# A change to a kernel

A Trainium2 kernel in raw Bass. Each change is traced through the code before it is run; then its result is given, and at the end why.

## The inputs

From the reference program:

~~~python
D_MODEL = 2048
BATCH = 1
SEQ = 256
DEPTH = 1
DEC_BATCH = 8
DEC_SEQ = 8
PAST_LEN = 2048
PAGE_SIZE = 128
RWKV_WIDTH = D_MODEL // 2
HEAD_DIM = 64
N_HEADS = RWKV_WIDTH // HEAD_DIM
POOL_WIDTH = D_MODEL // 2
POOL_WINDOWS = (2, 4, 8, 16)
N_POOL_GROUPS = len(POOL_WINDOWS)
POOL_GROUP = POOL_WIDTH // N_POOL_GROUPS
POOL_BUF = max(POOL_WINDOWS) - 1
PLE_DIM = 256
DECAY_RANK = max(32, int(round(1.8 * D_MODEL ** 0.5 / 32)) * 32)
AAA_RANK = max(32, int(round(1.8 * D_MODEL ** 0.5 / 32)) * 32)
MV_RANK = max(32, int(round(1.3 * D_MODEL ** 0.5 / 32)) * 32)
N_BRANCH = 2
IN_COLS = 4 * RWKV_WIDTH + 2 * POOL_WIDTH + N_BRANCH * D_MODEL
RMS_EPS = 1e-6
GN_EPS = 64e-5
DECAY_SCALE = 0.606531
kernel_name = "rwkv7_pool_gated_hybrid_step"
_drawn_inputs = setup_inputs
def setup_inputs(seed: int = 0) -> dict:
    key = jax.random.key(seed)
    ks = iter(jax.random.split(key, 48))
    nrm = lambda shape, s: jax.random.normal(next(ks), shape, jnp.float32) * s
    uni = lambda shape: jax.random.uniform(next(ks), shape, jnp.float32)
    L, R, P, D = DEPTH, RWKV_WIDTH, POOL_WIDTH, D_MODEL
    return {
        "x_prompt": nrm((BATCH, SEQ, D), 1.0),
        "x_sample": nrm((DEC_BATCH, DEC_SEQ, D), 1.0),
        "state_wkv": nrm((L, DEC_BATCH, N_HEADS, HEAD_DIM, HEAD_DIM), 0.3),
        "state_shift": nrm((L, DEC_BATCH, D), 1.0),
        "state_pool": nrm((L, DEC_BATCH, POOL_BUF, P), 1.0),
        "p_prompt": nrm((L, BATCH, SEQ, PLE_DIM), 1.0),
        "p_sample": nrm((L, DEC_BATCH, DEC_SEQ, PLE_DIM), 1.0),
        "norm_pre": 1.0 + nrm((L, D), 0.05),
        "norm_post": 1.0 + nrm((L, D), 0.05),
        "w_in": nrm((L, D, IN_COLS), D ** -0.5),
        "mu_rkv": uni((L, 3, R)),
        "mu_lora": uni((L, 3, D)),
        "w0": nrm((L, R), 1.0),
        "w1": nrm((L, D, DECAY_RANK), D ** -0.5),
        "w2": nrm((L, DECAY_RANK, R), 0.5 * DECAY_RANK ** -0.5),
        "a0": nrm((L, R), 0.1),
        "a1": nrm((L, D, AAA_RANK), D ** -0.5),
        "a2": nrm((L, AAA_RANK, R), 0.5 * AAA_RANK ** -0.5),
        "v0": nrm((L - 1, R), 0.1),
        "v1": nrm((L - 1, D, MV_RANK), D ** -0.5),
        "v2": nrm((L - 1, MV_RANK, R), 0.5 * MV_RANK ** -0.5),
        "k_k": 0.85 + nrm((L, R), 0.05),
        "k_a": 1.0 + nrm((L, R), 0.05),
        "r_k": nrm((L, R), 0.1),
        "ln_w": 1.0 + nrm((L, R), 0.05),
        "ln_b": nrm((L, R), 0.01),
        "pool_w": nrm((L, N_POOL_GROUPS, POOL_GROUP, POOL_GROUP), POOL_GROUP ** -0.5),
        "pool_scale": 1.0 + nrm((L, P), 0.05),
        "w_branch": nrm((L, N_BRANCH, R, D), R ** -0.5),
        "w_out": nrm((L, D, D), D ** -0.5),
        "w_ple": nrm((L, PLE_DIM, D), PLE_DIM ** -0.5),
        "w_ple_gate": nrm((L, D, D), D ** -0.5),
    }
def setup_inputs(seed=0):
    import zlib
    import numpy as np
    out = dict(_drawn_inputs(seed))
    spreads = {}
    factors = {'k_k': 19.081, 'ln_b': 21.841, 'pool_scale': 2.856, 'ln_w': 4.417}
    for name, (base, spread) in spreads.items():
        noise = np.random.default_rng([zlib.crc32(name.encode()), seed]).standard_normal(out[name].shape)
        drawn = base * np.exp(spread * noise) if base else spread * noise
        out[name] = __import__('jax').numpy.asarray(drawn.astype(out[name].dtype))
    for name, factor in factors.items():
        out[name] = (out[name] * factor).astype(out[name].dtype)
    return out
~~~

## The kernel

This version passes the check below. Parts that the changes do not touch are left out, as marked.

~~~python
from contextlib import ExitStack
import numpy as np
import concourse.bass as bass
from concourse import mybir
F32 = mybir.dt.float32
F32R = mybir.dt.float32r
BF16 = mybir.dt.bfloat16
ALU = mybir.AluOpType
ACT = mybir.ActivationFunctionType
ds = bass.ds
P = 128
D = 2048
# ... lines 13 to 15 left out
HD = 64
# ... lines 17 to 19 left out
T = TP + NB * TB
# ... lines 21 to 23 left out
G = T // C
# ... lines 25 to 59 left out
MU_R, MU_K, MU_V, W0, A0, K_K, K_A, R_K, LN_W, LN_B, OM_R, OM_K, OM_V, OM_KA = range(14)
NPAR, NROW = 14, 10
# ... lines 62 to 64 left out
CF = {}
CM = {}
def _columns(table, *widths):
    at = 0
    for name, width in widths:
# ... lines 70 to 76 stand in the diff
def shape_constants():
    f = np.zeros((P, N_CF), np.float32)
    p = np.arange(P)
    head, row = p // HD, p % HD
    def put(table, arr, name, value):
        a, b = table[name]
        arr[:, a:b] = value.reshape(P, b - a)
    put(CF, f, "ident", np.eye(P))
    put(CF, f, "istk", (row[:, None] == np.arange(HD)[None]))
    same = head[:, None] == head[None]
# ... lines 87 to 92 stand in the diff
    put(CF, f, "batch", (row // TB)[:, None] == np.arange(NB)[None])
    put(CF, f, "eps", np.broadcast_to(np.array([RMS_EPS, GN_EPS]), (P, 2)))
    put(CF, f, "count", np.broadcast_to(np.array([[1.0 / min(t + 1, w) for t in range(16)] for w in WINDOWS]), (P, 4, 16)))
    put(CF, f, "upper", (row % OCT < 4) * 1.0)
    put(CF, f, "lowers", (row % OCT >= 4) * 1.0)
    put(CF, f, "unit", (row % 4)[:, None] == np.arange(4)[None])
    put(CF, f, "octs", (row // OCT)[:, None] == np.arange(C // OCT)[None])
    m = np.zeros((P, N_CM), np.float32)
    s, t = row[:, None, None], np.arange(C)[None, None, :]
    g = np.arange(G)[None, :, None]
    seq = (g < GP) | (s // TB == t // TB)
    put(CM, m, "incl", (s <= t) & seq)
    def level(b):
        inside = (s // (2 * b) == t // (2 * b)) & ((s // b) % 2 == 0) & ((t // b) % 2 == 1)
        return np.broadcast_to(inside, (P, GP, C))
    put(CM, m, "inner", (s // OCT == t // OCT) & (s < t) & seq)
# ... lines 109 to 111 left out
    def diagonal(x):
        x = np.broadcast_to(x, (P, G, C))[:, :, None, :] & (head[:, None, None, None] == np.arange(2)[None, None, :, None])
        return x
    put(CM, m, "strict", diagonal((s < t) & seq))
    put(CM, m, "lower", diagonal((s > t) & seq))
    return f, m
def build(nc, x_prompt, x_sample, state_wkv, state_shift, state_pool, p_prompt, p_sample, norm_pre, norm_post,
# ... lines 119 to 121 left out
    with ExitStack() as ctx:
        base = (nc.sbuf_base + 31) // 32 * 32
        used = {}
        def at(word, name, shape, dt=F32):
            size = int(np.prod(shape[1:])) * (2 if dt == BF16 else 4)
            used[name] = (word, word + (size + 3) // 4)
            return nc.alloc_sbuf_tensor_at(name, list(shape), dt, offset=base + 4 * word)
        class Region:
            def __init__(self, start):
                self.next = start
            def take(self, name, shape, dt=F32):
                t = at(self.next, name, shape, dt)
                self.next = (used[name][1] + 7) // 8 * 8
                return t
# ... lines 136 to 141 stand in the diff
        hl = fixed.take("hl", [P, KT * TS], F32R)
        wraw = fixed.take("wraw", [P, SLOTS, KC * P])
        wh = fixed.take("wh", [P, SLOTS, KC * P], F32R)
        wl = fixed.take("wl", [P, SLOTS, KC * P], F32R)
        ya_start = fixed.next
        yf = fixed.take("yf", [P, PAIRS * T])
        gp = fixed.take("gp", [P, 8, T])
        t1 = fixed.take("t1", [RANK, T])
        la = fixed.take("la", [RANK, T])
        arena = fixed.next
        r1 = Region(arena)
        zsh = r1.take("zsh", [P, T])
        kS = r1.take("kS", [P, T])
        rS = r1.take("rS", [P, T])
        vS = r1.take("vS", [P, T])
        gS = r1.take("gS", [P, T])
        cur_p = r1.take("cur_p", [P, NPAR])
        cur_m = r1.take("cur_m", [P, NPAR])
# ... lines 160 to 164 left out
        dh = at(used["xt"][0], "dh", [P, KT * T])
        ht = r0.take("ht", [P, 2, D])
        xw = at(used["ht"][0], "xw", [P, 4, T])
# ... lines 168 to 172 left out
        lw1 = at(ya_start, "lw1", [P, KT, RANK])
        la1 = at(used["lw1"][1], "la1", [P, KT, RANK])
        junk = at(used["la1"][1], "junk", [P, D])
        assert used["junk"][1] <= used["gp"][1]
# ... lines 177 to 192 left out
        sq = r1.take("sq", [P, T])
# ... lines 194 to 196 left out
        cl = r1.take("cl", [P, T])
        rn = r1.take("rn", [P, T])
        pd = r1.take("pd", [P, T])
        pi = r1.take("pi", [P, T])
        kf = r1.take("kf", [P, T])
        bv = r1.take("bv", [P, T])
        kkn = r1.take("kkn", [P, T])
# ... lines 204 to 207 left out
        ARB = r1.take("ARB", [P, G, C])
        ARK = r1.take("ARK", [P, G, C])
# ... lines 210 to 216 left out
        tails = r1.take("tails", [P, 2, C])
        xpB = at(used["sq"][0], "xpB", [P, NB, C])
        xpK = r1.take("xpK", [P, NB, C])
        so = r1.take("so", [P, NB, C])
# ... lines 221 to 227 stand in the diff
        rows2 = scratch.take("rows2", [P, G, 2, 4])
        quad = scratch.take("quad", [P, G, 4])
        cross = scratch.take("cross", [P, G, 4])
        half_way = scratch.take("half_way", [P, G, 4])
        octo = scratch.take("octo", [P, G, OCT])
        rows4 = scratch.take("rows4", [P, G, 4, 4])
        assert scratch.next <= used["rn"][1]
        parts = at(used["cl"][0], "parts", [P, G, 5, 4])
        rows4b = at(used["parts"][1] + 4, "rows4b", [P, G, 4, 4])
        assert used["rows4b"][1] <= used["cl"][1]
        uS = r1.take("uS", [P, 8, T])
        r2 = Region(used["gS"][1])
# ... lines 240 to 244 left out
        utok = at(used["spt"][0], "utok", [NB * TB + BUF, R])
# ... lines 246 to 251 left out
        ue1 = at(used["ybh"][0], "ue1", [P, 2, EXT])
        ue2 = at((used["ue1"][1] + 7) // 8 * 8, "ue2", [P, 2, EXT])
        assert used["ue2"][1] <= used["ybh"][1]
        ues = (ue, ue1, ue2, ue)
        ytmp = at(used["t1"][0], "ytmp", [P, 2, T])
        mh = at(ya_start, "mh", [P, KT * T], F32R)
        r3 = Region(used["gt"][1])
        ml = r3.take("ml", [P, KT * T], F32R)
        ga = r3.take("ga", [P, 2, T])
        assert r3.next <= used["yah"][0] and r2.next <= used["uS"][0]
        r4 = Region(used["uS"][0])
# ... lines 263 to 266 left out
        o2 = at(used["ybh"][0], "o2", [P, KT * T])
# ... lines 268 to 272 left out
        emb = at(used["ml"][0], "emb", [P, EMB, T])
        wple0 = r4.take("wple0", [P, 7, 2 * P])
        wple1 = at(used["cm"][0], "wple1", [P, 5, 2 * P])
        wple2 = at(used["t1"][0], "wple2", [P, 2, 2 * P])
        assert used["wple1"][1] <= used["cm"][1] and used["wple2"][1] <= used["la"][1]
# ... lines 278 to 283 left out
        assert r5.next <= used["gt"][1]
        g3 = ga
        ytk = at(ya_start, "ytk", [P, 2, 3 * P])
        xt2 = at(used["hh"][0], "xt2", [P, 3, D])
        pt = at(used["xt2"][1], "pt", [P, 3, PLE])
        x1h = at(used["hh"][0], "x1h", [P, KT * T], F32R)
        x1l = at(used["hl"][0], "x1l", [P, KT * T], F32R)
        end = max(b for _, b in used.values())
        room = (nc.sbuf_usable_end if not callable(nc.sbuf_usable_end) else nc.sbuf_usable_end())
        assert base + 4 * end <= room, (base + 4 * end, room)
        assert used["S0n"][0] >= used["xw"][1] and used["S0n"][1] <= used["hT"][0]
        assert used["pt"][1] <= used["hl"][1] and used["la1"][1] <= used["gp"][1]
        acc = [ctx.enter_context(nc.psum_tensor(f"acc{i}", [P, 512], F32)) for i in range(2)]
        B01, B23, B45 = [ctx.enter_context(nc.psum_tensor(f"wide{i}", [P, 1024], F32)) for i in range(3)]
        B = [w[:, 512 * i:512 * (i + 1)] for w in (B01, B23, B45) for i in range(2)]
        sems = {}
        for name in """y_out0 y_out1 root_table lo_ready x_in0 x_in1 x_in2 eout sout const_in rows_in rows2_in lora_in map_in filled
            last_done rows_out cur_p_ready lw2_in s0_in s0d_ready par_done xw_ready xw_used cur_m_ready acc_free vbd_ready
# ... lines 302 to 310 stand in the diff
            s_ps xpb_ready mean_ps mixed pyb_ps ybl_ready mb_ready ml_ready o2_ready x1l_ready g3m yo_ready raw0 raw1
            raw2 raw3 dve_step waits""".split():
            sems[name] = ctx.enter_context(nc.semaphore(name))
        s = sems
        def cfs(name):
            a, b = CF[name]
            return cf[:, a:b]
        def cms(name):
            a, b = CM[name]
            return cm[:, a:b]
        ident, istk, ones2, mean2, meand = [cfs(n) for n in ("ident", "istk", "ones2", "mean2", "meand")]
        def half(q):
            return slice(HD * q, HD * q + HD)
        def grp(t):
            return t[:, :].rearrange("p (g c) -> p g c", g=G)
        def flat(t, g):
            return t[:, g].rearrange("p h c -> p (h c)")
        def tok(g):
# ... lines 329 to 337 left out
        def _(sp):
# ... lines 339 to 351 left out
            sp.dma_start(cf[:, 0:N_CF_FIRST], const_f[:, 0:N_CF_FIRST]).then_inc(s["const_in"], 16)
# ... lines 353 to 407 left out
        def _(pool):
# ... lines 409 to 434 left out
            pool.dma_start(cf[:, N_CF_FIRST:N_CF], const_f[:, N_CF_FIRST:N_CF]).then_inc(s["map_in"], 16)
            pool.dma_start(cm[:, :], const_m).then_inc(s["map_in"], 16)
# ... lines 437 to 451 left out
            pool.wait_ge(s["map_in"], 32)
            def mix(r):
# ... lines 454 to 461 left out
                gp_.tensor_scalar(kf[:, :], aS[:, :], cur_m[:, K_A:K_A + 1], cur_m[:, OM_KA:OM_KA + 1],
                                  ALU.mult, ALU.add).then_inc(s["kf_ready"], 1)
                wait_alone("kf_ready", r * 2 + 1)
                gp_.tensor_tensor(kf[:, :], kf[:, :], kS[:, :], ALU.mult).then_inc(s["kf_ready"], 1)
# ... lines 466 to 468 left out
                gp_.tensor_tensor(aS[:, :], aS[:, :], pi[:, :], ALU.mult).then_inc(s["api_ready"], 1)
# ... lines 470 to 500 left out
            with pool.Fori(1, PAIRS) as q:
# ... lines 502 to 507 left out
                wait_alone("s0t_ready", q * 2)
# ... lines 509 to 514 left out
            pool.wait_ge(s["y_done"], PAIRS)
# ... lines 516 to 525 left out
            pool.dma_start(pw[:, :, :], pool_w[0].rearrange("g (k p) n -> p (g k) n", p=P)).then_inc(s["map_in"], 16)
# ... lines 527 to 543 left out
            for m in range(EMB):
                pool.dma_start(embedding_weights(m).rearrange("p (k n) -> p k n", k=2),
                               wple_v[:, :, m * P:(m + 1) * P]).then_inc(s["map_in"], 16)
        @block.scalar
        def _(act):
            A = nc.scalar
            def split_hi(count, j, rounds):
# ... lines 551 to 554 left out
                A.copy(wh[:, slot, :], wraw[:, slot, :]).then_inc(s["hi_ready"], 1)
# ... lines 556 to 558 left out
            def evac_mixed(mu, bank, used_chunks, last):
# ... lines 560 to 566 left out
                A.mul(zb[:, :, 0], bank[:, T:TS], m).then_inc(s["zsh_ready"], 1)
# ... lines 568 to 576 left out
            for t in range(3):
                n = P if t < 2 else NB * TB
                act.wait_ge(s[f"x_in{t}"], 16 if t < 2 else 32)
                A.activation(junk[0:n, :], xt[0:n, t, :], ACT.Square, accum_out=stat[0:n, t:t + 1]).then_inc(s["x_stat"], 1)
                act.wait_ge(s["x_stat"], 2 * t + 2)
                A.activation(stat[0:n, t:t + 1], stat[0:n, t:t + 1], ACT.Sqrt, scale=1.0 / D,
                             bias=cfs("eps")[0:n, 0:1]).then_inc(s["x_stat"], 1)
            for j in range(2):
                split_hi(0, j, 0)
            for c in range(4):
                act.wait_ge(s["hT_done"], 8 + 2 * (c + 1))
                A.copy(hh[:, 4 * c * TS:4 * (c + 1) * TS], hT[:, 4 * c * TS:4 * (c + 1) * TS]).then_inc(s["hh_done"], 1)
# ... lines 589 to 594 left out
            for j in range(CH_FIRST):
                if j + AHEAD >= SLOTS:
                    ahead(0, 0, j)
                if j == 2:
                    act.wait_ge(s["dh_done"], 4)
                    act.wait_ge(s["last_ps"], 2)
                    A.copy(hlastT[:, 0:P], B[4][0:72, 0:P]).then_inc(s["last_done"], 1)
                    A.copy(hlastT[:, P:2 * P], B[5][0:72, 0:P]).then_inc(s["last_done"], 1)
                if j % 2 == 1 and j < 7:
# ... lines 604 to 611 left out
                    A.mul(zsh[:, 1:TP], bank[:, 0:TP - 1], m)
                    zb = zsh[:, TP:T].rearrange("p (b t) -> p b t", t=TB)
                    A.mul(zb[:, :, 1:TB], bank[:, TP:T].rearrange("p (b t) -> p b t", t=TB)[:, :, 0:TB - 1], m)
                    A.mul(zb[:, :, 0], bank[:, T:TS], m).then_inc(s["zsh_ready"], 1)
# ... lines 616 to 621 stand in the diff
                def out(n):
                    tile_out(q, n)
# ... lines 624 to 629 stand in the diff
                A.activation(sg[:, :], gS[:, :], ACT.Sigmoid).then_inc(s["sg_ready"], 1)
                act.wait_ge(s["kk_max"], r + 1)
                A.activation(rn[:, :], rn[:, :], ACT.Sqrt).then_inc(s["kk_norm"], 1)
                act.wait_ge(s["cum_ready"], r + 1)
                A.activation(pi[:, :], cl[:, :], ACT.Exp, scale=DECAY).then_inc(s["exp_ready"], 1)
                A.activation(pd[:, :], cl[:, :], ACT.Exp, scale=-DECAY).then_inc(s["exp_ready"], 1)
                act.wait_ge(s["cumx_ready"], r + 1)
                A.activation(pm[:, :], pm[:, :], ACT.Exp, scale=-DECAY).then_inc(s["exp_ready"], 1)
                go(1)
                act.wait_ge(s["vt_ps"], r + 1)
                A.copy(VtBD[:, :, :, :].rearrange("p g h c -> p (g h c)"), B45[:, 0:2 * T])
                for h in range(2):
                    A.copy(Vs[half(h)], B45[half(h), 0:2 * T].rearrange("p (g h c) -> p g h c", g=G, h=2)[:, :, h, :]
                           ).then_inc(s["vs_ready"], 1)
                act.wait_ge(s["ah_ready"], r + 1)
                for h in range(2):
                    A.copy(aBD[half(h), :, h, :], ar[half(h), 0, :].rearrange("p (g c) -> p g c", g=G))
                act.wait_ge(s["bh_ready"], r + 1)
                for h in range(2):
                    A.copy(bBD[half(h), :, h, :], grp(bU)[half(h)]).then_inc(s["bbd_ready"], 1)
# ... lines 650 to 652 left out
                act.wait_ge(s["z_ps"], r + 1)
                zp = B45.rearrange("p (b n) -> p b n", b=NB)
                A.copy(Zs[:, 1, :].rearrange("p (b t) -> p b t", t=TB), zp[:, :, TB:2 * TB])
                A.copy(S0D[:, :, :], zp[:, :, 2 * TB:2 * TB + C]).then_inc(s["s0d_ready"], 1)
                for h in range(2):
                    A.copy(ZaBD[half(h), h, :].rearrange("p (b t) -> p b t", t=TB), zp[half(h), :, 0:TB]
                           ).then_inc(s["zabd_ready"], 1)
                out(1)
                act.wait_ge(s["bt_ps"], r + 1)
                A.copy(BtBD[:, :, :, :].rearrange("p g h c -> p (g h c)"), B45[:, 0:2 * TP])
                act.wait_ge(s["kt_ps"], r + 1)
                A.copy(KtBD[:, :, :, :].rearrange("p g h c -> p (g h c)"), B23[:, 0:2 * TP])
# ... lines 665 to 669 left out
                for h in range(2):
                    A.copy(YBD[half(h), :, h, :], Y[half(h)]).then_inc(s["ybd_ready"], 1)
                act.wait_ge(s["tail_ps"], r + 1)
                for h in range(2):
                    A.copy(tails[half(h)], B[5][half(h), 0:4 * C].rearrange("p (n h c) -> p n h c", n=2, h=2)[:, :, h, :]
                           ).then_inc(s["tails_ready"], 1)
                for g in range(GP):
                    if g:
                        act.wait_ge(s["s_ready"], r * GP + g)
                        A.mul(Sd[:, :], Ss[:, g - 1, :], pd[:, C * g + C - 1:C * g + C]).then_inc(s["sd_ready"], 1)
# ... lines 680 to 682 left out
                for h in range(2):
                    A.copy(UBD[half(h), :, h, :], Us[half(h)]).then_inc(s["ubd_ready"], 1)
                act.wait_ge(s["s_ready"], r * GP + GP)
                for h in range(2):
                    A.copy(SBD[half(h), 0:GP - 1, h, :], Ss[half(h), 0:GP - 1, :]).then_inc(s["sbd_ready"], 1)
                for h in range(2):
# ... lines 689 to 699 stand in the diff
                act.wait_ge(s["chunk_used"], q * CH_STEP + (BASE_STEP + 12))
                A.activation(gsig[:, :], acc[1][:, 0:T], ACT.Sigmoid).then_inc(s["gsig_ready"], 1)
            with act.Fori(1, PAIRS) as q:
                mix(q - 1, q)
# ... lines 704 to 706 left out
            def high_y(m):
                act.wait_ge(s["yb_ready"], m + 1)
                A.copy(ybh[:, m * T:(m + 1) * T], ytmp[:, m % 2, :]).then_inc(s["yb_done"], 1)
            early(0)
            act.wait_ge(s["y_done"], PAIRS)
            A.copy(yah[:, :], yf[:, :]).then_inc(s["yah_ready"], 1)
# ... lines 713 to 718 left out
            for j in range(2, 10):
# ... lines 720 to 724 left out
                if j == 3:
                    act.wait_ge(s["utok_ps"], 4)
                    for n in range(2):
                        A.copy(utok[:, 512 * n:512 * (n + 1)], B[4 + n][0:NB * TB + BUF, :]).then_inc(s["utok_ev"], 1)
# ... lines 729 to 735 left out
            for i in range(EARLY):
# ... lines 737 to 739 left out
                A.copy(mh[:, T * i:T * (i + 1)], mm_[:, i % 2, :]).then_inc(s["mh_ready"], 1)
            with act.Fori(EARLY // 2, KT // 2) as n:
                for m in range(2):
# ... lines 743 to 754 left out
                    A.copy(mh[:, ds(n * (2 * T) + m * T, T)], mm_[:, m, :]).then_inc(s["mh_ready"], 1)
            def square_tile(n, m):
# ... lines 757 to 760 left out
                A.activation(sqo[:, m, :], acc[m][:, 0:T], ACT.Square).then_inc(s["so_ready"], 1)
            def turned_tile(u):
                if u < KT:
                    act.wait_ge(s["xT_ps"], u + 1)
                    A.copy(xT[:, T * u:T * (u + 1)], B[u % 4][:, 0:T]).then_inc(s["xT_ready"], 1)
                else:
                    act.wait_ge(s["pT_ps"], u - KT + 1)
                    A.copy(pT[:, u - KT, :], B[4 + u - KT][:, 0:T]).then_inc(s["xT_ready"], 1)
            act.wait_ge(s["chunk_used"], BASE_OUT)
            act.wait_ge(s["ml_ready"], KT)
            A.activation(sqo[:, 0, 0:1], cfs("eps")[:, 0:1], ACT.Sqrt).then_inc(s["root_table"], 1)
# ... lines 772 to 783 left out
            A.activation(sacc[:, :], B[5][:, 0:T], ACT.Sqrt, bias=cfs("eps")[:, 0:1]).then_inc(s["srt"], 1)
            def embedding_out(i):
                act.wait_ge(s["ple_ps"], i + 1)
                A.copy(emb[:, i, :], B[i % 4][:, 0:T]).then_inc(s["emb_done"], 1)
            for i in range(FRONT - 3):
                embedding_out(i)
            for k in range(0, KT, 2):
                act.wait_ge(s["x1b"], k // 2 + 1)
                A.copy(x1h[:, T * k:T * (k + 2)], xT[:, T * k:T * (k + 2)]).then_inc(s["x1h_ready"], 1)
# ... lines 793 to 809 left out
            def token_tile(i, m, stored=None):
# ... lines 811 to 813 left out
                A.copy(ytk[:, m, 0:2 * P], B[2 + m][:, 0:2 * P]).then_inc(s["ytk_ready"], 1)
                A.copy(ytk[0:NB * TB, m, 2 * P:3 * P], B[2 + m][0:NB * TB, 2 * P:3 * P]).then_inc(s["ytk_ready"], 1)
# ... lines 816 to 834 left out
        def _(dve):
# ... lines 836 to 843 left out
            def tile_out(q, n):
# ... lines 845 to 850 left out
                if n < 3 and not (isinstance(q, int) and q == PAIRS):
                    dve.wait_ge(s["zsh_ready"], q * 3 + n + 1)
                    V.scalar_tensor_tensor((kS, rS, vS)[n][:, :], bank, cur_p[:, (OM_K, OM_R, OM_V)[n]:(OM_K, OM_R, OM_V)[n] + 1],
                                           zsh[:, :], ALU.mult, ALU.add).then_inc(s["acc_free"], 1)
                elif n < 4:
                    V.tensor_copy((kS, rS, vS, gS)[n][:, :], bank).then_inc(s["acc_free"], 1)
                else:
# ... lines 858 to 861 left out
                    else:
                        dve.wait_ge(s["gsig_ready"], q)
                        V.tensor_tensor(t[:, where], bank, gsig[:, :], ALU.mult).then_inc(s["acc_free"], 1)
            def row_parameters():
# ... lines 866 to 868 left out
                V.tensor_scalar(par[:, OM_R * PAIRS:(OM_V + 1) * PAIRS], par[:, 0:3 * PAIRS], -1.0, 1.0,
                                ALU.mult, ALU.add).then_inc(s["par_done"], 1)
                V.tensor_scalar(par[:, OM_KA * PAIRS:(OM_KA + 1) * PAIRS], par[:, K_A * PAIRS:(K_A + 1) * PAIRS], -1.0, 1.0,
                                ALU.mult, ALU.add).then_inc(s["par_done"], 1)
# ... lines 873 to 904 left out
            for c in range(4):
                dve.wait_ge(s["hh_done"], c + 1)
                V.tensor_tensor(hl[:, 4 * c * TS:4 * (c + 1) * TS], hT[:, 4 * c * TS:4 * (c + 1) * TS],
                                hh[:, 4 * c * TS:4 * (c + 1) * TS].bitcast(F32), ALU.subtract).then_inc(s["h_split"], 1)
# ... lines 909 to 919 left out
            V.tensor_tensor(dhv[:, :, 1:TP], hTv[:, :, 0:TP - 1], hTv[:, :, 1:TP], ALU.subtract).then_inc(s["dh_done"], 1)
            for b in range(NB):
                a = TP + TB * b
                V.tensor_tensor(dhv[:, :, a + 1:a + TB], hTv[:, :, a:a + TB - 1], hTv[:, :, a + 1:a + TB],
                                ALU.subtract).then_inc(s["dh_done"], 1)
            V.tensor_tensor(dhv[:, :, TP:T:TB], hTv[:, :, T:TS], hTv[:, :, TP:T:TB], ALU.subtract).then_inc(s["dh_done"], 1)
            dve.wait_ge(s["dh_done"], 4 + NB + 3)
            split_lo(0, 3)
            for j in range(CH_FIRST):
                if j + AHEAD >= SLOTS:
                    ahead(0, j)
                for k in MAP_TILES[j]:
                    for m, mu in enumerate((MUW, MUA)):
                        n = 2 * k + m
                        if n >= 4:
                            dve.wait_ge(s["xw_used"], n - 3)
                        V.scalar_tensor_tensor(xw[:, n % 4, :], dhv[:, k, :], par2[:, mu + k:mu + k + 1], hTv[:, k, 0:T],
                                               ALU.mult, ALU.add).then_inc(s["xw_ready"], 1)
                if j % 2 == 1:
                    tile_out(0, j // 2)
            dve.wait_ge(s["map_in"], 32)
            V.tensor_copy(terms[:, :, 1, :], cfs("unit").unsqueeze(1).to_broadcast([P, G, 4])).then_inc(s["base_step"], 1)
            def quad_row(k):
                return [4 * (i // 4) + k for i in range(32)]
            def oct_row(k):
                return [OCT * (i // OCT) + k for i in range(32)]
            def mix(r, q):
                def go(j):
                    ahead(q * CH_STEP + BASE_STEP, j)
                def out(n):
                    tile_out(q, n)
                go(0)
# ... lines 952 to 957 stand in the diff
                V.tensor_tensor_scan(cl[:, :], cfs("segment"), pm[:, :], 0.0, ALU.mult, ALU.add).then_inc(s["cum_ready"], 1)
                dve.wait_ge(s["cum_ready"], r + 1)
                V.tensor_tensor(pm[:, :], cl[:, :], pm[:, :], ALU.subtract).then_inc(s["cumx_ready"], 1)
                dve.wait_ge(s["kk_norm"], r + 1)
                V.reciprocal(rn[:, :], rn[:, :]).then_inc(s["kk_rn"], 1)
                dve.wait_ge(s["cur_m_ready"], r + 1)
                dve.wait_ge(s["kf_ready"], r * 2 + 2)
                V.scalar_tensor_tensor(sq[:, :], rS[:, :], cur_m[:, R_K:R_K + 1], kf[:, :], ALU.mult, ALU.mult
                                       ).then_inc(s["rk_ready"], 1)
                dve.wait_ge(s["kk_rn"], r + 1)
                V.scalar_tensor_tensor(kkn[:, :], kS[:, :], cur_m[:, K_K:K_K + 1], rn[:, :], ALU.mult, ALU.mult
# ... lines 969 to 971 left out
                V.scalar_tensor_tensor(ar[:, 0, :], kkn[:, :], -1.0, pm[:, :], ALU.mult, ALU.mult).then_inc(s["ah_ready"], 1)
                dve.wait_ge(s["api_ready"], r + 1)
                V.tensor_tensor(bU[:, :], kkn[:, :], aS[:, :], ALU.mult).then_inc(s["bh_ready"], 1)
                V.tensor_tensor(ar[:, 1, :], rS[:, :], pd[:, :], ALU.mult).then_inc(s["rh_ready"], 1)
                dve.wait_ge(s["ah_ready"], r + 1)
# ... lines 977 to 987 left out
                V.tensor_tensor(Tm[:, :, :], sb[:, :, 0, :], cms("inner").rearrange("p (g c) -> p g c", g=G), ALU.mult
# ... lines 989 to 1000 left out
                V.tensor_scalar(cross[:, :, :], inner[:, :, 4:8], cfs("upper"), None, ALU.mult).then_inc(s["base_step"], 1)
# ... lines 1002 to 1022 left out
                V.tensor_scalar(octo[:, :, 0:4], quad[:, :, :], cfs("upper"), None, ALU.mult).then_inc(s["base_step"], 1)
                for k in range(4):
                    V.stream_shuffle(rows4[:, :, k, :], quad[:, :, :], oct_row(4 + k)).then_inc(s["base_step"], 1)
                V.tensor_scalar(parts[:, :, 4, :], quad[:, :, :], cfs("lowers"), None, ALU.mult).then_inc(s["base_step"], 1)
# ... lines 1027 to 1030 left out
                V.tensor_reduce(half_way[:, :, :], parts[:, :, 0:4, :].rearrange("p g k j -> p g j k"), mybir.AxisListType.X,
                                ALU.add).then_inc(s["base_step"], 1)
# ... lines 1033 to 1040 left out
                V.tensor_reduce(octo[:, :, 4:8], parts[:, :, :, :].rearrange("p g k j -> p g j k"), mybir.AxisListType.X,
                                ALU.add).then_inc(s["base_step"], 1)
# ... lines 1043 to 1053 left out
                for n in range(LEVELS):
# ... lines 1055 to 1063 left out
                    V.tensor_tensor(Yf, B[1][:, 0:TP], Yf, ALU.add).then_inc(s["y_ready"], 1)
                go(4 + LEVELS)
                for g in range(GP):
# ... lines 1067 to 1075 left out
                    decay = pd[:, C * g + C - 1:C * g + C]
                    if g == 0:
                        V.tensor_scalar(Ss[:, 0, :], B[0][:, 0:C], decay, None, ALU.mult).then_inc(s["s_ready"], 1)
                    else:
                        dve.wait_ge(s["sd_ready"], r * (GP - 1) + g)
                        V.scalar_tensor_tensor(Ss[:, g, :], B[0][:, 0:C], decay, Sd[:, :], ALU.mult, ALU.add).then_inc(s["s_ready"], 1)
                    if g in (1, 3):
                        go(8 + g // 2)
                    if g == 2:
                        out(3)
                dve.wait_ge(s["tails_ready"], r * 2 + 2)
                V.tensor_tensor(xpB[:, :, :], tails[:, 0, :].unsqueeze(1).to_broadcast([P, NB, C]),
# ... lines 1088 to 1095 stand in the diff
                                S0D[:, :, :].rearrange("p b c -> p (b c)"), ALU.add).then_inc(s["send_ready"], 1)
                go(11)
# ... lines 1098 to 1104 stand in the diff
                dve.wait_ge(s["sgs_ready"], r + 1)
                V.tensor_tensor(yf[:, ds(r * T, T)], dO[:, :], sg[:, :], ALU.mult).then_inc(s["y_done"], 1)
                out(5)
            dve.wait_ge(s["filled"], 2 + 8)
            with dve.Fori(1, PAIRS) as q:
# ... lines 1110 to 1115 left out
            count = cfs("count").rearrange("p (g t) -> p g t", t=16)
            steps = 3
            def window(g, pause=None, between=None):
# ... lines 1119 to 1127 left out
                for n in range(g + 1):
# ... lines 1129 to 1134 left out
                    V.tensor_tensor(dst[:, :, 2 * h - 1:E], src[:, :, 2 * h - 1:E], src[:, :, h - 1:E - h], ALU.add
# ... lines 1136 to 1143 left out
                V.tensor_tensor(u[:, :, 0:16], head[:, :, :], u[:, :, 0:16], ALU.subtract).then_inc(s["mixed"], 1)
                V.scalar_tensor_tensor(u[:, :, 16:TP], src[:, :, BUF + 16:BUF + TP], 1.0 / w, u[:, :, 16:TP],
                                       ALU.mult, ALU.subtract).then_inc(s["mixed"], 1)
                for k in range(2):
                    us = u[:, k, TP:T].rearrange("p (b t) -> p b t", b=NB)
                    V.scalar_tensor_tensor(us, src[:, k, BUF + TP:E].rearrange("p (b t) -> p b t", b=NB)[:, :, BUF:BUF + TB],
                                           1.0 / w, us, ALU.mult, ALU.subtract).then_inc(s["mixed"], 1)
            def lower_y(m):
                dve.wait_ge(s["yb_done"], m + 1)
                V.tensor_tensor(ybl[:, m * T:(m + 1) * T], ytmp[:, m % 2, :], ybh[:, m * T:(m + 1) * T].bitcast(F32),
                                ALU.subtract).then_inc(s["ybl_ready"], 1)
# ... lines 1155 to 1167 left out
            dve.wait_ge(s["yah_ready"], 1)
            V.tensor_tensor(yal[:, :], yf[:, :], yah[:, :].bitcast(F32), ALU.subtract).then_inc(s["yal_ready"], 1)
# ... lines 1170 to 1187 left out
            def early_merge(i):
# ... lines 1189 to 1193 left out
                V.tensor_tensor(mm_[:, i % 2, :], sa, sb_, ALU.add).then_inc(s["m_ready"], 1)
                dve.wait_ge(s["mh_ready"], i + 1)
                V.tensor_tensor(ml[:, T * i:T * (i + 1)], mm_[:, i % 2, :], mh[:, T * i:T * (i + 1)].bitcast(F32),
                                ALU.subtract).then_inc(s["ml_ready"], 1)
# ... lines 1198 to 1204 left out
            with dve.Fori(EARLY // 2, KT // 2) as n:
                for m in range(2):
# ... lines 1207 to 1215 left out
                    V.tensor_tensor(mm_[:, m, :], ga[:, m, :], gb[:, m, :], ALU.add).then_inc(s["m_ready"], 1)
                    dve.wait_ge(s["mh_ready"], i + 1)
                    V.tensor_tensor(ml[:, ds(n * (2 * T) + m * T, T)], mm_[:, m, :],
                                    mh[:, ds(n * (2 * T) + m * T, T)].bitcast(F32), ALU.subtract).then_inc(s["ml_ready"], 1)
            def out_tile(n, m, first=False):
# ... lines 1221 to 1228 left out
                else:
                    dve.wait_ge(s["sacc_ready"], i)
                    V.tensor_tensor(sacc[:, :], sacc[:, :], sqo[:, m, :], ALU.add).then_inc(s["sacc_ready"], 1)
# ... lines 1232 to 1248 left out
            def summed(k):
                dve.wait_ge(s["x1a"], k // 2 + 1)
                dve.wait_ge(s["xT_ready"], k + 2)
                V.tensor_tensor(wide(xT, k), wide(xT, k), wide(o2, k), ALU.add).then_inc(s["x1b"], 1)
            def lower_part(k):
                dve.wait_ge(s["x1h_ready"], k // 2 + 1)
                V.tensor_tensor(wide(x1l, k), wide(xT, k), wide(x1h, k).bitcast(F32), ALU.subtract).then_inc(s["x1l_ready"], 1)
# ... lines 1256 to 1263 left out
            def gate_tile(n, m, first=False, last=False):
# ... lines 1265 to 1275 left out
                V.tensor_tensor(yo[:, m, :], g3[:, m, :], xT[:, ds(n * (2 * T) + m * T, T)], ALU.add).then_inc(s["yo_ready"], 1)
# ... lines 1277 to 1285 left out
        def _(pe):
            M = nc.tensor
# ... lines 1288 to 1325 left out
            class Stream:
                def __init__(self, q):
                    self.q, self.at = q, 0
                def advance(self, n):
                    q = self.q
                    first = isinstance(q, int) and q == 0
                    for _ in range(n):
# ... lines 1333 to 1338 left out
                        self.at += 1
            first = Stream(0)
            for c in range(4):
# ... lines 1342 to 1346 left out
                for k in range(4):
                    w, a = slice(P * k, P * (k + 1)), slice(TS * k, TS * (k + 1))
                    M.matmul(acc[0][:, 0:TS], wh[:, 0, w], hh[:, a], start=k == 0, stop=False)
                    M.matmul(acc[0][:, 0:TS], wh[:, 0, w], hl[:, a], start=False, stop=False)
                pe.wait_ge(s["lo_ready"], 1)
                for k in range(4):
                    w, a = slice(P * k, P * (k + 1)), slice(TS * k, TS * (k + 1))
                    M.matmul(acc[0][:, 0:TS], wl[:, 0, w], hh[:, a], start=False, stop=False)
                first.at = 4
            for j in range(1, CH_FIRST):
# ... lines 1357 to 1362 left out
                    transpose(B[5][0:72, 0:P], hlast[:, 72:144]).then_inc(s["last_ps"], 1)
                    pe.wait_ge(s["lora_in"], 32)
                for n in [2 * k + m for k in MAP_TILES[j] for m in range(2)]:
                    k = n // 2
                    pe.wait_ge(s["xw_ready"], n + 1)
# ... lines 1368 to 1374 stand in the diff
                pe.wait_ge(s["lw2_in"], r * 32 + 32)
                pe.wait_ge(s["act_start"], 2)
# ... lines 1377 to 1384 stand in the diff
                    last = transpose(B45[:, P * g:P * (g + 1)], flat(vBD, g))
                last.then_inc(s["vt_ps"], 1)
                st.advance(AFTER["values"])
                pe.wait_ge(s["rk_ready"], r + 1)
                M.matmul(B[3][:, 0:T], ones2, sq[:, :], start=True, stop=True).then_inc(s["rk_ps"], 1)
# ... lines 1390 to 1393 left out
                pe.wait_ge(s["s0t_ready"], r * 2 + 2)
                for b in range(NB):
                    last = M.matmul(B45[:, P * b:P * b + 2 * TB + C], S0T[:, b, :], zr[:, b, :], start=True, stop=True)
                last.then_inc(s["z_ps"], 1)
                pe.wait_ge(s["bbd_ready"], r * 2 + 2)
                pe.wait_ge(s["kbd_ready"], r * 2 + 2)
                for g in range(G):
                    last = M.matmul(B01[:, P * g:P * (g + 1)].rearrange("p (a c) -> p a c", a=2), flat(bBD, g),
# ... lines 1402 to 1404 left out
                for g in range(G):
                    last = M.matmul(B23[:, P * g:P * (g + 1)].rearrange("p (a c) -> p a c", a=2), flat(kBD, g),
                                    ar[:, :, tok(g)], start=True, stop=True)
                last.then_inc(s["score_ps"], 1)
                pe.wait_ge(s["zabd_ready"], r * 2 + 2)
                for g in range(G):
                    last = M.matmul(B[4][:, tok(g)], flat(aBD, g), bU[:, tok(g)], start=True, stop=True)
# ... lines 1412 to 1426 left out
                def update(n):
# ... lines 1428 to 1442 left out
                for g in range(GP):
                    M.matmul(B[2][:, 0:C], flat(AKBD, g), Vs[:, g, :], start=True, stop=g == 0)
                    if g == 0:
                        M.matmul(B[2][:, C:2 * C], flat(AKBD, G - 1), Vs[:, G - 1, :], start=True, stop=False)
                        last = M.matmul(B[2][:, C:2 * C], ZaBD[:, :, :].rearrange("p h c -> p (h c)"), istk, start=False, stop=True)
                    else:
                        pe.wait_ge(s["s_ready"], r * GP + g)
                        last = M.matmul(B[2][:, 0:C], flat(aBD, g), Ss[:, g - 1, :], start=False, stop=True)
                    last.then_inc(s["rhs_ps"], 1)
                    st.advance(AFTER["chain_rhs"])
# ... lines 1453 to 1455 left out
                    last = M.matmul(B[3][:, 0:C], flat(YBD, g), RHS[:, 0, :], start=True, stop=True)
                    if g == 0:
                        last = M.matmul(B[3][:, C:2 * C], flat(YBD, G - 1), RHS[:, 1, :], start=True, stop=True)
                    last.then_inc(s["u_ps"], 1)
                    st.advance(AFTER["chain_u"])
                    M.matmul(B[0][:, 0:C], flat(KtBD, g), Vs[:, g, :], start=True, stop=False)
                    pe.wait_ge(s["u_ready"], r * GP + g + 1)
                    M.matmul(B[0][:, 0:C], flat(BtBD, g), Us[:, g, :], start=False, stop=True).then_inc(s["s_ps"], 1)
                    st.advance(AFTER["chain_state"] if g < GP - 1 else AFTER["chain_end"])
                pe.wait_ge(s["ubd_ready"], r * 2 + 2)
                for g in range(G):
                    if g == 1:
                        pe.wait_ge(s["sbd_ready"], r * 2 + 2)
                    o = B[4][:, tok(g)]
                    M.matmul(o, flat(VtBD, g), ARK[:, g, :], start=True, stop=False)
                    if g == G - 1:
                        M.matmul(o, ident, Zs[:, 1, :], start=False, stop=False)
                    elif g:
                        M.matmul(o, flat(SBD, g - 1), ar[:, 1, tok(g)], start=False, stop=False)
                    last = M.matmul(o, flat(UBD, g), ARB[:, g, :], start=False, stop=True)
                last.then_inc(s["o_ps"], 1)
                pe.wait_ge(s["endbd_ready"], r * 2 + 2)
                transpose(B[0][:, 0:P], EndBD[:, :, :].rearrange("p h c -> p (h c)")).then_inc(s["end_ps"], 1)
                for name in ("xpb_ready", "xpk_ready"):
                    pe.wait_ge(s[name], r + 1)
# ... lines 1481 to 1493 stand in the diff
            def last_rows():
                pe.wait_ge(s["acc_free"], ACC_ALL)
                for k in range(8):
                    last = transpose(B[4 + k // 4][0:NB * TB + BUF, P * (k % 4):P * (k % 4 + 1)], uS[:, k, TP - BUF:T])
# ... lines 1498 to 1507 left out
            def pool_map(m):
# ... lines 1509 to 1511 left out
                for k in range(2):
                    last = M.matmul(B[2 + m % 2][:, 0:T], pw[:, m // 2 * 2 + k, P * (m % 2):P * (m % 2) + P],
# ... lines 1514 to 1531 left out
            pe.wait_ge(s["map_in"], 48)
# ... lines 1533 to 1590 left out
            M.matmul(B[5][:, 0:T], meand, sacc[:, :], start=True, stop=True).then_inc(s["ssq_ps"], 1)
# ... lines 1592 to 1612 left out
            pe.wait_ge(s["map_in"], 16 * (3 + EMB))
# ... lines 1614 to 1657 left out
~~~

## The check

Each version is built for the chip and then run in the instruction-level simulator with its race detector on. The run must end, and the outputs must be finite and agree with the reference within bounds. A version can fail by a data race, a semaphore race, a deadlock, NaN or inf, wrong values, a read of memory that it has not written, or a refusal by the build. The simulator fills memory that was never written with NaN and refuses most reads of bytes that still belong to an earlier tile.

## Change 1, to the kernel above

~~~diff
--- before.py
+++ after.py
@@ -70,7 +70,7 @@
         table[name] = (at, at + width)
         at += width
     return at
-N_CF = _columns(CF, ("ident", P), ("eps", 2), ("istk", HD), ("ones2", P), ("mean2", P), ("meand", P), ("segment", T),
+N_CF = _columns(CF, ("ident", P), ("eps", 2), ("istk", HD), ("ones2", P), ("mean2", P), ("meand", P), ("dev2", P), ("segment", T),
                 ("batch", NB), ("count", 4 * 16), ("upper", 1), ("lowers", 1), ("unit", 4), ("octs", OCT))
 N_CF_FIRST = CF["eps"][1]
 N_CM = _columns(CM, ("inner", T), ("incl", T), ("strict", 2 * T), ("lower", 2 * T), ("level", LEVELS * TP))
@@ -87,6 +87,7 @@
     put(CF, f, "ones2", same * 1.0)
     put(CF, f, "mean2", same / HD)
     put(CF, f, "meand", np.full((P, P), 1.0 / D))
+    put(CF, f, "dev2", np.eye(P) - same / HD)
     tok = np.arange(T)
     first = np.where(tok < TP, tok % C == 0, tok % TB == 0)
     put(CF, f, "segment", np.broadcast_to(1.0 - first, (P, T)))
@@ -136,6 +137,7 @@
         fixed = Region(0)
         cf = fixed.take("cf", [P, N_CF])
         cm = fixed.take("cm", [P, N_CM], BF16)
+        ones_r, mean_r, dev_r = [at(used["cf"][0] + CF[n][0], n + "_r", [P, P], F32R) for n in ("ones2", "mean2", "dev2")]
         par = fixed.take("par", [P, NPAR * PAIRS])
         par2 = fixed.take("par2", [P, NPAR2])
         hh = fixed.take("hh", [P, KT * TS], F32R)
@@ -221,7 +223,13 @@
         zr = at(used["Y"][0], "zr", [P, NB, 2 * TB + C])
         assert used["zr"][1] <= used["Tm"][1]
         eo = r1.take("eo", [P, P])
-        O_s, dO, dsq, sd, gsig = cl, pd, pi, kf, rn
+        keys_h = at(used["ARB"][0], "keys_h", [P, T], F32R)
+        keys_l = at(used["ARK"][0], "keys_l", [P, T], F32R)
+        O_h = at(used["cl"][0], "O_h", [P, T], F32R)
+        O_l = at(used["kkn"][0], "O_l", [P, T], F32R)
+        dsq_h = at(used["rn"][0], "dsq_h", [P, T], F32R)
+        dsq_l = at(used["kf"][0], "dsq_l", [P, T], F32R)
+        dO, dsq, sd, gsig = pd, pi, kf, rn
         terms = r1.take("terms", [P, G, 5, 4])
         scratch = Region(used["rn"][0])
         inner = scratch.take("inner", [P, G, OCT])
@@ -302,9 +310,9 @@
             a_ready kf_ready sg_ready sgs_ready exp_ready api_ready kbd_ready bbd_ready tail_ready dpl_ready
             tails_ready xpk_ready end_ready send_ready lora2_ps yal_ready pool_in utok_ev chunk_used x2_in
             xT_ready x1a x1b ytk_ready ple_ps hi_ready zsh_ready hT_ps x_stat hT_done hh_done dh_done last_ps act_start
-            s0t_ready ksq_ready decay_in kk_max kk_norm cum_ready cumx_ready ah_ready bh_ready z_ps zabd_ready vt_ps
+            s0t_ready ksq_ready ksq_lo sum_lo decay_in kk_max kk_norm cum_ready cumx_ready ah_ready bh_ready z_ps zabd_ready vt_ps
             vs_ready bt_ps y_ready ybd_ready x_ready base_step kt_ps tail_ps s_ready sd_ready endbd_ready
-            sbd_ready ubd_ready end_ps o_ps o_ready send_ps dev_ready dsq_ready var_ps sd_done y_done yah_ready
+            sbd_ready ubd_ready end_ps o_ps o_ready send_ps dsq_ready var_ps sd_done y_done yah_ready
             gsig_ready yb_ready gates_ready yb_done utok_ps sb_ready m_ready mh_ready so_ready xT_ps pT_ps emb_done sacc_ready ssq_ps srt
             x1h_ready g3_ready yt_ps par_ready chain h_rows h_split kk_ps kk_rn rk_ready kkn_ready rh_ready rk_ps
             bv_ready score_ps ark_ready t_ps t_ready m_ps rhs_ps rhs_ready u_ps u_ready
@@ -616,6 +624,9 @@
             act.wait_ge(s["xw_used"], 2 * KT)
             A.activation(t1[:, :], B[0][0:RANK, 0:T], ACT.Tanh).then_inc(s["act_start"], 1)
             A.copy(la[:, :], B[1][0:RANK, 0:T]).then_inc(s["act_start"], 1)
+            act.wait_ge(s["map_in"], 32)
+            for n, t in (("ones2", ones_r), ("mean2", mean_r), ("dev2", dev_r)):
+                A.copy(t[:, :], cfs(n)).then_inc(s["act_start"], 1)
             def mix(r, q):
                 def go(j):
                     ahead(q * CH_STEP + BASE_STEP, q * (CH_STEP // SLOTS) + BASE_STEP // SLOTS, j)
@@ -624,6 +635,8 @@
                 go(0)
                 act.wait_ge(s["cur_m_ready"], r + 1)
                 A.activation(sq[:, :], kS[:, :], ACT.Square, scale=cur_m[:, K_K:K_K + 1]).then_inc(s["ksq_ready"], 1)
+                act.wait_ge(s["ksq_ready"], r * 2 + 1)
+                A.copy(keys_h[:, :], sq[:, :]).then_inc(s["ksq_ready"], 1)
                 act.wait_ge(s["lora2_ps"], r + 1)
                 A.activation(pm[:, :], B[0][:, 0:T], ACT.Sigmoid, bias=cur_m[:, W0:W0 + 1]).then_inc(s["decay_in"], 1)
                 A.activation(aS[:, :], B[1][:, 0:T], ACT.Sigmoid, bias=cur_m[:, A0:A0 + 1]).then_inc(s["a_ready"], 1)
@@ -689,11 +702,13 @@
                     A.copy(EndBD[half(h), h, :], Ss[half(h), GP - 1, :]).then_inc(s["endbd_ready"], 1)
                 go(10)
                 act.wait_ge(s["o_ps"], r + 1)
-                A.copy(O_s[:, :], B[4][:, 0:T]).then_inc(s["o_ready"], 1)
+                A.copy(O_h[:, :], B[4][:, 0:T]).then_inc(s["o_ready"], 1)
                 act.wait_ge(s["end_ps"], r + 1)
                 A.copy(eo[:, :], B[0][:, 0:P]).then_inc(s["end_ready"], 1)
-                act.wait_ge(s["dev_ready"], r + 1)
-                A.activation(dsq[:, :], dO[:, :], ACT.Square).then_inc(s["dsq_ready"], 1)
+                act.wait_ge(s["mean_ps"], r + 1)
+                A.activation(dsq[:, :], B[5][:, 0:T], ACT.Square).then_inc(s["dsq_ready"], 1)
+                act.wait_ge(s["dsq_ready"], r * 2 + 1)
+                A.copy(dsq_h[:, :], dsq[:, :]).then_inc(s["dsq_ready"], 1)
                 go(11)
                 act.wait_ge(s["var_ps"], r + 1)
                 A.activation(sd[:, :], B[2][:, 0:T], ACT.Sqrt, bias=cfs("eps")[:, 1:2]).then_inc(s["sd_done"], 1)
@@ -952,6 +967,8 @@
                 dve.wait_ge(s["s0_in"], r * 128 + 128)
                 for h in range(2):
                     V.transpose(S0T[half(h), :, half(h)], S0n[half(h), :, :]).then_inc(s["s0t_ready"], 1)
+                dve.wait_ge(s["ksq_ready"], r * 2 + 2)
+                V.tensor_tensor(keys_l[:, :], sq[:, :], keys_h[:, :].bitcast(F32), ALU.subtract).then_inc(s["ksq_lo"], 1)
                 dve.wait_ge(s["kk_ps"], r + 1)
                 V.tensor_scalar(rn[:, :], B[2][:, 0:T], 1e-24, None, ALU.max).then_inc(s["kk_max"], 1)
                 dve.wait_ge(s["decay_in"], r + 1)
@@ -1088,8 +1105,10 @@
                                 cfs("batch").unsqueeze(2).to_broadcast([P, NB, C]), ALU.mult).then_inc(s["xpb_ready"], 1)
                 go(10)
                 out(4)
-                dve.wait_ge(s["mean_ps"], r + 1)
-                V.tensor_tensor(dO[:, :], O_s[:, :], B[5][:, 0:T], ALU.subtract).then_inc(s["dev_ready"], 1)
+                dve.wait_ge(s["o_ready"], r + 1)
+                V.tensor_tensor(O_l[:, :], B[4][:, 0:T], O_h[:, :].bitcast(F32), ALU.subtract).then_inc(s["sum_lo"], 1)
+                dve.wait_ge(s["dsq_ready"], r * 2 + 2)
+                V.tensor_tensor(dsq_l[:, :], dsq[:, :], dsq_h[:, :].bitcast(F32), ALU.subtract).then_inc(s["sum_lo"], 1)
                 dve.wait_ge(s["send_ps"], r + 1)
                 dve.wait_ge(s["s0d_ready"], r + 1)
                 V.tensor_tensor(so[:, :, :].rearrange("p b c -> p (b c)"), B[3][:, :],
@@ -1098,7 +1117,7 @@
                 dve.wait_ge(s["sd_done"], r + 1)
                 V.reciprocal(sd[:, :], sd[:, :]).then_inc(s["dve_step"], 1)
                 dve.wait_ge(s["dve_step"], r * 3 + 1)
-                V.scalar_tensor_tensor(dO[:, :], dO[:, :], cur_m[:, LN_W:LN_W + 1], sd[:, :], ALU.mult, ALU.mult).then_inc(s["dve_step"], 1)
+                V.scalar_tensor_tensor(dO[:, :], B[5][:, 0:T], cur_m[:, LN_W:LN_W + 1], sd[:, :], ALU.mult, ALU.mult).then_inc(s["dve_step"], 1)
                 dve.wait_ge(s["dve_step"], r * 3 + 2)
                 V.scalar_tensor_tensor(dO[:, :], dO[:, :], cur_m[:, LN_B:LN_B + 1], bv[:, :], ALU.add, ALU.add).then_inc(s["dve_step"], 1)
                 dve.wait_ge(s["dve_step"], r * 3 + 3)
@@ -1368,7 +1387,7 @@
                     M.matmul(B[n % 2][0:RANK, 0:T], (lw1, la1)[n % 2][:, k, :], xw[:, n % 4, :],
                              start=k == 0, stop=k == KT - 1).then_inc(s["xw_used"], 1)
             AFTER = dict(maps=13, key_norm=6, values=4, bonus=9, scores=8, keys=2, product=3,
-                         update=2, chain_rhs=2, chain_u=2, chain_state=1, mean=4, chain_end=3, inner=6)
+                         update=2, chain_rhs=2, chain_u=2, chain_state=1, mean=6, chain_end=3, inner=6)
             def mix(r, q):
                 st = Stream(q)
                 pe.wait_ge(s["last_done"], 2)
@@ -1377,8 +1396,9 @@
                 M.matmul(B[0][:, 0:T], lw2[:, :], t1[:, :], start=True, stop=True)
                 M.matmul(B[1][:, 0:T], la2[:, :], la[:, :], start=True, stop=True).then_inc(s["lora2_ps"], 1)
                 st.advance(AFTER["maps"])
-                pe.wait_ge(s["ksq_ready"], r + 1)
-                M.matmul(B[2][:, 0:T], ones2, sq[:, :], start=True, stop=True).then_inc(s["kk_ps"], 1)
+                pe.wait_ge(s["ksq_lo"], r + 1)
+                M.matmul(B[2][:, 0:T], ones_r[:, :], keys_h[:, :], start=True, stop=False)
+                M.matmul(B[2][:, 0:T], ones_r[:, :], keys_l[:, :], start=False, stop=True).then_inc(s["kk_ps"], 1)
                 st.advance(AFTER["key_norm"])
                 pe.wait_ge(s["vbd_ready"], r * 2 + 2)
                 for g in range(G):
@@ -1481,13 +1501,16 @@
                 M.matmul(B[3][:, :], flat(UBD, G - 1), xpB[:, :, :].rearrange("p b c -> p (b c)"), start=True, stop=False)
                 M.matmul(B[3][:, :], flat(VtBD, G - 1), xpK[:, :, :].rearrange("p b c -> p (b c)"), start=False, stop=True
                          ).then_inc(s["send_ps"], 1)
-                pe.wait_ge(s["o_ready"], r + 1)
-                M.matmul(B[5][:, 0:T], mean2, O_s[:, :], start=True, stop=True).then_inc(s["mean_ps"], 1)
+                pe.wait_ge(s["sum_lo"], r * 2 + 1)
+                M.matmul(B[5][:, 0:T], dev_r[:, :], O_h[:, :], start=True, stop=False)
+                M.matmul(B[5][:, 0:T], dev_r[:, :], O_l[:, :], start=False, stop=True).then_inc(s["mean_ps"], 1)
                 st.advance(AFTER["mean"])
-                pe.wait_ge(s["dsq_ready"], r + 1)
-                M.matmul(B[2][:, 0:T], mean2, dsq[:, :], start=True, stop=True).then_inc(s["var_ps"], 1)
+                pe.wait_ge(s["sum_lo"], r * 2 + 2)
+                M.matmul(B[2][:, 0:T], mean_r[:, :], dsq_h[:, :], start=True, stop=False)
+                M.matmul(B[2][:, 0:T], mean_r[:, :], dsq_l[:, :], start=False, stop=True).then_inc(s["var_ps"], 1)
                 st.advance(TILES_STEP * KT - st.at)
             pe.wait_ge(s["map_in"], 32)
+            pe.wait_ge(s["act_start"], 4)
             with pe.Fori(1, PAIRS) as q:
                 mix(q - 1, q)
             mix(PAIRS - 1, PAIRS)
~~~

### Trace

1. Hunks in order.
- `_columns`: adds `("dev2", P)` before `segment`, so `N_CF` grows by 128 words.
- `put(CF, f, "dev2", ...)`: writes I − same/64.
- `ones_r, mean_r, dev_r`: F32R names over columns of `cf`.
- `O_s` goes. `keys_h`/`keys_l` lie on ARB/ARK, `O_h` on cl, `O_l` on kkn, `dsq_h` on rn, `dsq_l` on kf.
- Semaphores: `ksq_lo` and `sum_lo` arrive, `dev_ready` goes.
- ACT start: waits `map_in` 32, then three in-place copies with `act_start` increments.
- ACT mix: `keys_h`, `O_h`, a square from B[5], `dsq_h`.
- DVE mix: `keys_l`, `O_l`, `dsq_l`; `dO` now comes from B[5].
- PE: `mean` 4 to 6, three products become hi/lo pairs, plus a wait `act_start` 4.

2. Constants. Columns are ident 0..128, eps 128..130, istk 130..194, ones2 194..322, mean2 322..450, meand 450..578, dev2 578..706. `N_CF_FIRST` stays 130, so dev2 comes with the Pool DMA. That DMA and `cm` bring `map_in` to 32, and ACT waits for 32. The next `map_in` increment follows `y_done`, so 32 means both landed. Each copy reads and writes the same bytes. The values 1, 1/64, 63/64 and −1/64 are short binary fractions, so F32R rounding changes none of them.

3. Are these addresses legal? Word 194 is 4-byte aligned, which is the operand rule in the Trainium skill's SBUF page. It is not a multiple of 8 words, while other placements such as `used["parts"][1] + 4` (word 104 of cl) are. No printed line demands 32 bytes, so this remains a builder risk and not a finding.

4. `act_start` has five increments: tanh 1, la 2, ones 3, mean 4, dev 5. PE waits only for 4 before its mixes. Can it read `dev_r` too early? Its first read follows `pe.wait_ge(s["sum_lo"], r * 2 + 1)`. DVE raises that after `o_ready`, and ACT raises `o_ready` on `O_h`, issued long after the dev copy. ACT is strict FIFO by the TensorE page, and the completion of `O_h` stands behind the copy. The chain dev copy, `O_h`, `O_l`, PE orders it. The short count therefore does no harm.

5. Key norm, r=0. ACT writes `sq` (`ksq_ready` 1), waits 1, and writes `keys_h` (2). DVE waits 2, writes `keys_l`, and raises `ksq_lo` to 1. PE waits 1 and then uses both. For r=1 the values are 3, 4 and `ksq_lo` 2; for r=7 they are 15, 16 and 8. DVE waits for `kk_ps` only after `keys_l`, so there is no cycle. Before it stand `go(0)` and the `s0_in` transposes, neither needing this product; PE has already advanced 13 weight tiles.

6. Does `keys_h` overwrite live ARB? PE reads ARB of r−1 in the output product, before `o_ps`; ACT waited on that before `O_h` of r−1. `keys_l` on ARK is protected because DVE waited `o_ready` of r−1. At r=0 ACT has waited `xw_used` 2·KT, after every xw product, hence after the DVE reads of dh and hT. The full early-arena layout is left out. ARB and ARK are refilled after `score_ps`, which PE raises after the key product. The bonus later overwrites `sq` from DVE, which has waited `ksq_ready` and has itself finished the subtraction before `kk_ps`.

7. Output part, r=0. ACT copies B[4] to `O_h`, `o_ready` 1. DVE waits it and reads B[4] with one PSUM input, `sum_lo` 1. PE waits 1 and writes B[5], `mean_ps` 1. ACT squares B[5] (`dsq_ready` 1), waits, and writes `dsq_h` (2). DVE waits 2, writes `dsq_l`, `sum_lo` 2. PE waits 2 and writes B[2], `var_ps`. At r=7 the sum values are 15 and 16. ACT and DVE never read B[4] or B[5] together: `o_ready` separates the first pair, and `sd_done` puts the DVE read of B[5] after the square.

8. Could PE now hang? Previously the mean product needed only ACT; now it also waits for DVE, which stands behind `out(4)`. `out(4)` needs weight tiles 64..79 of the step finished. Tiles before the mean, if product and update occur in each of three levels: 13+6+4+9+8+2+6=48, plus 3·(3+2)=15, plus 3·5+7=22, total 85. The placement of `product` is left out; used once it would give 79. The passing ACT order bears on this: `go(10)` precedes the O copy that PE already awaited. With four slots and AHEAD inferred as 3 from `j + AHEAD >= SLOTS` beside the initial `split_lo(0, 3)`, `go(10)` refills the slot of chunk 9, whose use ends at tile 80. So tile 80 was reached before the old mean, and `out(4)` can finish.

9. The advance of 6 gives 91 of 96. Chunk 11 was prepared earlier, and accumulator 1 was freed by `out(3)`. ACT `go(11)` needs tile 88, reached in this advance before the variance wait. The remaining advance is 5, still nonnegative. Nothing in it requires `out(5)`, which frees tile 5's accumulator afterwards.

10. Aliases. `dsq_l` shares kf with `sd`, and `dsq_h` shares rn with `gsig`; ACT writes both later names after `act.wait_ge(s["var_ps"], r + 1)`, when PE has read both parts. `O_l` on kkn follows the DVE uses of kkn. The next `pi` write by ACT also follows `var_ps`, hence the DVE read of `dsq`. Left-out Pool reads of kkn cannot be checked, though the product chain through scores to `o_ps` stands after the printed uses.

11. DVE now reads B[5] late, for `dO`. The next PE write there is the value transpose of mix r+1. PE first waits `ksq_lo` r+2 in count, raised by a later DVE instruction than `dO`; that orders it. After the last mix, `last_rows` waits `ACC_ALL`, whose final DVE increment is `out(5)`, after `dO`. The value of the constant is left out, but its name and the six outputs agree.

12. Values: dev times (hi+lo) equals O minus its head mean, and its square averaged by `mean_r` gives the variance. Accumulation is start True, then False, in one bank with nothing between. Moving width is 320, inside a bank. F32R tensors are all written under F32R names by ACT or DVE, constants included.

13. Space grows 512 bytes per partition; the total cannot be formed from the printed lines.

14. No certain fault was found. The riskiest access is the late B[5] read, closed by the next mix's `pe.wait_ge(s["ksq_lo"], r + 1)`. Residual risks are the odd constant offsets, unseen early layout and space. The forecast is a pass.

Verdict before the run: it passes the check (chance of passing: 77 in 100).

### Result

The version was refused by the build.

~~~text
AssertionError: SBUF tensor ones2_r_51 offset=17288 not aligned to 32
  line 1678, in kernel: build(nc, *args)
  line 140, in build: ones_r, mean_r, dev_r = [at(used["cf"][0] + CF[n][0], n + "_r", [P, P], F32R) for n in ("ones2", "mean2", "dev2")]
  line 129, in at: return nc.alloc_sbuf_tensor_at(name, list(shape), dt, offset=base + 4 * word)
~~~

## Trying a fix

The build requires tensor offsets to be multiples of 32 bytes, and `ones2_r` at 17288 leaves remainder 8. Step 3 named the odd constant offset but took it as no finding; word 104 of `cl`, its counterexample, is a multiple of 8. `base` is rounded to 32, so the column decides: `ident` 128, `eps` 2 and `istk` 64 put `ones2` at word 194. The new `ones_r, mean_r, dev_r` line exposes this by allocating at columns; `mean2` at 322 and `dev2` at 578 have the same remainder. A repair must start all three at multiples of 8 words while `eps` still ends `N_CF_FIRST`. Moving `upper`, `lowers` and `unit`, six columns together, behind `eps` does so without padding. They still arrive with the Pool DMA.

~~~diff
--- before.py
+++ after.py
@@ -71,6 +71,6 @@
         at += width
     return at
-N_CF = _columns(CF, ("ident", P), ("eps", 2), ("istk", HD), ("ones2", P), ("mean2", P), ("meand", P), ("dev2", P), ("segment", T),
-                ("batch", NB), ("count", 4 * 16), ("upper", 1), ("lowers", 1), ("unit", 4), ("octs", OCT))
+N_CF = _columns(CF, ("ident", P), ("eps", 2), ("upper", 1), ("lowers", 1), ("unit", 4), ("istk", HD), ("ones2", P),
+                ("mean2", P), ("meand", P), ("dev2", P), ("segment", T), ("batch", NB), ("count", 4 * 16), ("octs", OCT))
 N_CF_FIRST = CF["eps"][1]
 N_CM = _columns(CM, ("inner", T), ("incl", T), ("strict", 2 * T), ("lower", 2 * T), ("level", LEVELS * TP))
~~~

`ones2`, `mean2` and `dev2` now start at words 200, 328 and 584, all multiples of 8, so the three offsets are aligned. The other new aliases start at region tensors, which are already aligned. `N_CF` and `N_CF_FIRST` keep their values, and the printed uses find columns by name. The 128 words for `dev2` remain, so the space total, the unseen early layout and the new PE wait on DVE are the remaining risks; a pass is expected. Chance of passing: 80 in 100.

The patched version read memory that it had not written, or went out of bounds.

~~~text
RuntimeError: Attempt to read data for sbuf tensor cf_49 (id: 6) accessed memory that's potentially conflicting with
  - ones2_r_51 (line 129, 
~~~

### A second try, on top of the first

The first fault is gone: the alignment refusal no longer appears, and a fault that it hid shows. The message is cut in its list and does not show the reading instruction. It says that a read named `cf_49` meets bytes of `ones2_r_51`, whose allocation is at line 129. At ACT start the loop `A.copy(t[:, :], cfs(n))` writes `ones2` in place under the name `ones_r`, so the bytes pass to that tensor. The key norm was moved to `ones_r`, but the bonus product, `M.matmul(B[3][:, 0:T], ones2, sq[:, :], ...)`, still reads them as `cf`; it is likely the refused read. That read must use the owning name while staying fp32, so `ones_r` with a bitcast serves. No other printed product reads `ones2` or `mean2` as `cf`.

~~~diff
--- before.py
+++ after.py
@@ -1407,5 +1407,5 @@
                 st.advance(AFTER["values"])
                 pe.wait_ge(s["rk_ready"], r + 1)
-                M.matmul(B[3][:, 0:T], ones2, sq[:, :], start=True, stop=True).then_inc(s["rk_ps"], 1)
+                M.matmul(B[3][:, 0:T], ones_r[:, :].bitcast(F32), sq[:, :], start=True, stop=True).then_inc(s["rk_ps"], 1)
                 st.advance(AFTER["bonus"])
                 pe.wait_ge(s["vs_ready"], r * 2 + 2)
~~~

The bonus product now reads the bytes under the name that last wrote them. Its values are still ones and zeros, and `ksq_lo` already orders PE behind the copy. The same bitcast form stands on `hh` and `keys_h`, so the build should take it. Remaining risks are a left-out read of those columns through `cf`, the in-place copy itself being the refused access, and later faults not yet reached; a pass is more likely than not. Chance of passing: 72 in 100.

The patched version passed the check.

The passing run bears out both causes and their mends: the reordered columns and the bonus read through `ones_r`. The first patch removes the misaligned offsets. The second only quiets the simulator's check: the bonus product reads the same bytes, with the same values and in the same order, and only the tensor it names differs. Neither gives up any part of the change; the patched version was not run on a chip. Word 104 is not "its counterexample": step 3 called it a multiple of 8, which supports the rule.

## Why change 1 failed

The build enforces 32-byte offsets, stricter than the element alignment that the Trainium skill's SBUF page asks of an operand. Before the change `Region.take` rounded `next` to 8 words, and printed placements inside a tensor were aligned too.

The second rule is the simulator's: while a tensor is the one that last wrote bytes, most reads of them through another tensor that overlaps it are refused, whatever value they hold. Before the change `ones2` and `mean2` had only the name `cf`.

On a chip. The build refuses this version, so no program exists and nothing reaches a chip.

The trace in hindsight. Step 3 went wrong. It worked out that word 194 is not a multiple of 8 words, then closed with "No printed line demands 32 bytes" and kept it as a residual risk. It had rightly noted that word 104, from `used["parts"][1] + 4`, is a multiple of 8; that was evidence for the rule, and the step did not use it.

The printed code pointed to the rule three times: `base = (nc.sbuf_base + 31) // 32 * 32`, `self.next = (used[name][1] + 7) // 8 * 8`, and the same rounding written by hand for `ue2`. Step 14 kept the offsets only as a residual risk, wrongly ranked the late `B[5]` read as the riskiest access, and forecast a pass.

Step 2 saw that each copy reads and writes the same bytes, but did not follow the older name to its later reader. The bonus product, which the change leaves alone, still read `ones2` through `cf`.

Step 4 holds: the patched version keeps the wait for 4 on `act_start` with five increments, and it passed.

To carry over. When a change places a tensor at a chosen offset with `alloc_sbuf_tensor_at`, check that the byte offset is a multiple of 32. Rounding to 32 bytes in the surrounding placement code is evidence of an allocator rule stricter than operand alignment. Where the new tensor overlaps another and writes there, look for every later read of those bytes through the other name, in unchanged lines too.
